# A change to a kernel

A Trainium2 kernel in raw Bass. Each change is traced through the code before it is run; then its result is given, and at the end why.

## The inputs

From the reference program:

~~~python
D_MODEL = 1024
BATCH = 1
SEQ = 256
DEPTH = 2
MEM_LEN = 256
D_FF = 2816
LN_EPS = 1e-5
RMS_EPS = 1e-6
ROPE_THETA = 10000.0
DEEPNORM_ALPHA = (2 * DEPTH) ** 0.25
DEEPNORM_BETA = (8 * DEPTH) ** -0.25
Q_BLOCK = 128
NEG_INF = -1e30
N_BRANCHES = 4
GMLP_CHUNK = 128
GMLP_GROUPS = 4
GMLP_WIDTH = 512
GMLP_GROUP_DIM = GMLP_WIDTH // GMLP_GROUPS
CONV_WIDTH = 512
CONV_K = 3
MLA_HEADS = 8
MLA_Q_RANK = 256
MLA_KV_RANK = 128
MLA_NOPE = 64
MLA_ROPE = 32
MLA_V = 64
NSA_HEADS = 8
NSA_KV_GROUPS = 2
NSA_HPG = NSA_HEADS // NSA_KV_GROUPS
NSA_DIM = 64
NSA_KV_WIDTH = NSA_KV_GROUPS * NSA_DIM
CMP_BLOCK = 32
CMP_STRIDE = 16
SLC_BLOCK = 64
SLC_TOPK = 8
WINDOW = 512
XATTN_HEADS = 4
XATTN_DIM = 128
IN_SPLITS = (GMLP_WIDTH, GMLP_WIDTH,
             CONV_WIDTH, CONV_WIDTH, CONV_WIDTH,
             MLA_Q_RANK, MLA_KV_RANK, MLA_ROPE,
             NSA_HEADS * NSA_DIM) + (NSA_KV_WIDTH,) * 6 + (NSA_HEADS * 3,) + (D_MODEL,) * N_BRANCHES
IN_WIDTH = sum(IN_SPLITS)
def setup_inputs(seed=0):
    out = dict(first_inputs(seed))
    for name, value in second_inputs(seed + 1).items():
        if name != "x":
            out[name + "_2"] = value
    return out
def setup_inputs(seed=0):
    import zlib
    import numpy as np
    out = dict(_drawn_inputs(seed))
    spreads = {}
    factors = {'b_in': 5.232,
     'gmlp_ln_g': 8.0,
     'gmlp_ln_b': 8.0,
     'gmlp_bs': 8.0,
     'mla_qnorm_g': 8.0,
     'mla_kvnorm_g': 8.0,
     'nsa_pe_k': 25.384,
     'nsa_pe_v': 8.0,
     'ple_norm_2': 14.339,
     'gla_gate_bias_2': 3.507,
     'gla_head_norm_2': 3.908,
     'lru_conv_b_2': 3.083,
     'lru_ba_2': 64.0,
     'lru_bx_2': 42.167,
     'hgrn_lb_logits_2': 8.0,
     'hgrn_head_norm_2': 2.842}
    for name, (base, spread) in spreads.items():
        noise = np.random.default_rng([zlib.crc32(name.encode()), seed]).standard_normal(out[name].shape)
        drawn = base * np.exp(spread * noise) if base else spread * noise
        out[name] = __import__('jax').numpy.asarray(drawn.astype(out[name].dtype))
    for name, factor in factors.items():
        out[name] = (out[name] * factor).astype(out[name].dtype)
    return out
~~~

## The kernel

This version passes the check below. Parts that the changes do not touch are left out, as marked.

~~~python
from contextlib import ExitStack
import numpy as np
import concourse.bass as bass
from concourse import mybir
P = 128
F32 = mybir.dt.float32
F32R = mybir.dt.float32r
BF16 = mybir.dt.bfloat16
ACT = mybir.ActivationFunctionType
ALU = mybir.AluOpType
AX = mybir.AxisListType
D = 1024
T = 256
DC = D // P
# ... lines 15 to 19 left out
LN_EPS, RMS_EPS = 1e-5, 1e-6
N_CMP, CMP = 15, 16
NEG = -1e30
Z_QL, Z_KVL, Z_V, Z_KC, Z_VC, Z_MISC, Z_KS, Z_KW, Z_VS, Z_VW, Z_Q = 0, 2, 3, 7, 8, 9, 10, 11, 12, 13, 14
Z_CC, Z_CH, Z_CB, Z_U, Z_N = 18, 22, 26, 30, 34
Z_UP, UP_CHUNKS = 21, 14
Z_GATES = 4 * DC
# ... lines 27 to 46 left out
def count_blocks():
    ffn = 3 * FC
    first = (2 * ffn + Z_N + 3 + Z_GATES + 4 * 4 + DC
# ... lines 50 to 117 left out
    after = (p[None] > p[:, None]) * NEG
# ... lines 119 to 128 left out
    def up(self, key, k=1):
        self.n[key] = self.n.get(key, 0) + k
        return self.value(key)
# ... lines 132 to 141 left out
def build_program(nc, stream, small, table, masks, mix_w, mix_b, wcmp, x_in, mem_in, p_in, out):
# ... lines 143 to 146 left out
    with ctx:
        def sb(name, shape, dt=F32):
            return ctx.enter_context(nc.sbuf_tensor(name, shape, dt))
        def sem(name):
            return ctx.enter_context(nc.semaphore(name))
# ... lines 152 to 154 left out
        X = sb("X", [P, DC, T])
        XHB = sb("XHB", [P, DC, T + 2], F32R)
        XLB = sb("XLB", [P, DC, T + 2], F32R)
        XH, XL = XHB[:, :, 0:T], XLB[:, :, 0:T]
        W8 = sb("W8", [P, DC, T])
        M = sb("M", [P, DC, T])
        Z = sb("Z", [P, Z_N, T])
        G = sb("G", [P, 2, DC, T])
        BH = sb("BH", [P, DC, T], F32R)
        BL = sb("BL", [P, DC, T], F32R)
        O = sb("O", [P, 4, T])
        PR = sb("PR", [P, 2, 512])
        PTS = sb("PTS", [P, 2, 512])
# ... lines 168 to 177 left out
        S3 = sb("S3", [P, 512])
# ... lines 179 to 183 left out
        nm = sb("nm", [P, 2, 2])
        ls = sb("ls", [P, 2, 2])
        rl = sb("rl", [P, 2, 2])
        KC = sb("KC", [P, 2, CMP])
        VCs = sb("VCs", [CMP, P])
        VCB = sb("VCB", [P, 4, P])
        c8 = sb("c8", [P, 6, 8])
# ... lines 191 to 196 stand in the diff
        hi_done, lo_done, block_begun = sem("hi_done"), sem("lo_done"), sem("block_begun")
# ... lines 198 to 203 stand in the diff
        p_split = sem("p_split")
        lam_abs, gate_abs, gate_ln, cum_ready, cum_exp, k_decayed = (sem("lam_abs"), sem("gate_abs"), sem("gate_ln"),
                                                                     sem("cum_ready"), sem("cum_exp"), sem("k_decayed"))
        lconv_done, lconv_hi, lconv_split = sem("lconv_done"), sem("lconv_hi"), sem("lconv_split")
        lam_ready, lru_a, lru_var, lru_sqrt = sem("lam_ready"), sem("lru_a"), sem("lru_var"), sem("lru_sqrt")
        gelu_arg, gelu_tanh, tanh_done = sem("gelu_arg"), sem("gelu_tanh"), sem("tanh_done")
        f_bounded, f_logged, states_done = sem("f_bounded"), sem("f_logged"), sem("states_done")
        o_squared, o_rstd = sem("o_squared"), sem("o_rstd")
        outs_scaled, outs_hi, outs_split = sem("outs_scaled"), sem("outs_hi"), sem("outs_split")
        act_step, dve_step = sem("act_step"), sem("dve_step")
        dve_act, dve_pe, act_dve, act_pe = sem("dve_act"), sem("dve_pe"), sem("act_dve"), sem("act_pe")
        scores_ready, pt_ready, o_ready, o_taken, y_ready = (sem("scores_ready"), sem("pt_ready"), sem("o_ready"),
                                                             sem("o_taken"), sem("y_ready"))
        out_stored, pool_const = sem("out_stored"), sem("pool_const")
        aside_ready, aside_taken = sem("aside_ready"), [sem(f"aside_taken{i}") for i in range(4)]
        lat_sq, lat_rstd, lat_scaled, lat_hi, lat_split = (sem("lat_sq"), sem("lat_rstd"), sem("lat_scaled"), sem("lat_hi"),
                                                           sem("lat_split"))
        v_centred, v_sq, v_rstd, v_normed = (sem("v_centred"), sem("v_sq"), sem("v_rstd"), sem("v_normed"))
        cx_built, kc_copied, vc_copied, kc_roped, q_roped = (sem("cx_built"), sem("kc_copied"), sem("vc_copied"),
                                                             sem("kc_roped"), sem("q_roped"))
        place_built, q_up, kv_up, ws_masked = sem("place_built"), sem("q_up"), sem("kv_up"), sem("ws_masked")
        cs_shifted, cs_exp, cmp_done = sem("cs_shifted"), sem("cs_exp"), sem("cmp_done")
        conv_split, us_split = sem("conv_split"), sem("us_split")
        def col(name, i=0, k=1):
            a = cols[name][0]
            return SM[:, a + i:a + i + k]
# ... lines 230 to 232 left out
        ONES, IDF = tab("ones"), tab("ident")
        QM = Z[:, 0:8, :]
        VM = W8[:, 0:4, :].rearrange("p (a b) t -> p a (b t)", a=2)
        VT = W8[:, 4:8, :].rearrange("p (a b) t -> p a (b t)", a=2)
        KX = O[:, 0:2, :].rearrange("p a (l n) -> p (a l) n", n=CMP)
        VX = O[:, 2:4, :].rearrange("p a (l n) -> p (a l) n", n=CMP)
        KM = M
# ... lines 240 to 245 stand in the diff
        flat = lambda v: v.rearrange("p a t -> p (a t)")
        ROOTS_G = [(S2, S3), (flat(G[:, 0, 0:2, :]), flat(G[:, 0, 2:4, :]))]
        ROOTS_H = [(S2, S3), (flat(O[:, 0:2, :]), flat(O[:, 2:4, :]))]
        def mla_unit(h):
            return dict(q=QM[:, h, :], k=KM[:, h, :], v=lambda kt: VM[:, kt, h * 64:h * 64 + 64], row=64 * (h % 2), width=64,
                        c=h // 2, first=True, last=h % 2 == 1, opens=h % 2 == 0, gate=None, scale=96 ** -0.5, full=False)
        def nsa_unit(u):
# ... lines 253 to 255 left out
            return dict(q=Z[s, Z_Q + c, :], k=Z[s, k, :], v=lambda kt: VSW[:, 2 * br + kt, s], row=64 * g, width=64, c=c,
                        first=False, last=u % 4 == 3, opens=u % 4 == 0, gate=3 * (4 * g + c) + 1 + br, scale=0.125, full=False)
        def cross_unit(h):
            return dict(q=Z[:, 4 + h, :], k=Z[:, h, :], v=lambda kt: Z[:, 8 + 2 * kt:10 + 2 * kt, :].rearrange(
                "p a t -> p (a t)")[:, h * P:h * P + P], row=0, width=P, c=h, first=True, last=True, opens=True, gate=None,
                scale=P ** -0.5, full=True)
        block = ctx.enter_context(nc.Block())
        @block.sync
        def _(sp):
            sp.dma_start(raw[:, 0, :], stream[0]).then_inc(raw_landed[0], 16)
            for h in range(2):
                sp.dma_start(X[:, 4 * h:4 * h + 4, :], x_in[:, 4 * h:4 * h + 4, :]).then_inc(x_landed[h], 16)
# ... lines 268 to 281 left out
        def _(pool):
            pool.memset(ZB[:, :], 0.0).then_inc(pool_const, 1)
            pool.memset(EPS[:, 0:1], LN_EPS).then_inc(pool_const, 1)
# ... lines 285 to 287 left out
            def low(j):
                r, s = j % RAW, j % SPLIT
                pool.tensor_tensor(wl[:, s, 0:512], raw[:, r, 0:512], wh[:, s, 0:512].bitcast(F32), ALU.subtract)
                pool.tensor_tensor(wl[:, s, 512:], raw[:, r, 512:], wh[:, s, 512:].bitcast(F32), ALU.subtract).then_inc(lo_done, 1)
# ... lines 292 to 300 left out
        def _(pe):
            t = Tally()
            t.n.update(block=0, chunk=0)
            def claim():
                m = t.n["chunk"]
                t.up("chunk")
                b = m % RING
                if m >= RING:
                    pe.wait_ge(bank_taken[b], t.value(("round", b)))
                t.up(("round", b))
                return R[:, b, :]
            def weights():
                n = t.n["block"]
                pe.wait_ge(lo_done, t.up("block"))
                return n % SPLIT
            def three(o, w, hi, lo, start, stop, begins=False, end=None):
                i = pe.matmul(o, wh[w], hi, start=start, stop=False, skip_group_check=True)
                if begins:
                    i.then_inc(block_begun, 1)
                pe.matmul(o, wh[w], lo, start=False, stop=False, skip_group_check=True)
                i = pe.matmul(o, wl[w], hi, start=False, stop=stop, skip_group_check=True)
                if end is not None:
                    i.then_inc(end, 1)
            def dense(hi, lo, k_tiles=DC, ready=None, width=T):
                s = weights()
                for j in range(8 // k_tiles):
                    o = claim()
                    for k in range(k_tiles):
                        if ready is not None and j == 0:
                            ready(k)
                        a = (j * k_tiles + k) * P
                        three(o[:, 0:width], (slice(None), s, slice(a, a + P)), hi[:, k, :], lo[:, k, :], k == 0,
                              k == k_tiles - 1, begins=j == 0 and k == 0, end=chunk_ready if k == k_tiles - 1 else None)
            def together(n, hi, lo, ready, width=T, lead=0):
                slots, outs = [], []
# ... lines 336 to 358 left out
            def tokens_major(hi, lo, per=2, tiles=DC, between=None):
# ... lines 360 to 377 left out
            def from_dve(k=1):
                pe.wait_ge(dve_pe, t.up(dve_pe, k))
            def from_act(k=1):
                pe.wait_ge(act_pe, t.up(act_pe, k))
            def taken(m):
                pe.wait_ge(bank_taken[m % RING], m // RING + 1)
            def split_ready(k):
# ... lines 385 to 393 left out
            def need(s, k=1):
                pe.wait_ge(s, t.up(s, k))
# ... lines 396 to 398 left out
            def means(wait):
                o = claim()
                for c in range(DC):
                    wait(c)
                    i = pe.matmul(o[:, 0:T], ONES, X[:, c, :], start=c == 0, stop=c == DC - 1, skip_group_check=True)
                i.then_inc(chunk_ready, 1)
            def ffn(kind, mean=None, lead=0):
                hi, lo, width = (XHB, XLB, T + 2) if kind == "ln" else (XH, XL, T)
# ... lines 407 to 416 left out
                def down(f, end=None, opens=False):
# ... lines 418 to 424 left out
                    for c in range(DC):
                        three(Y[:, c // 2, (c % 2) * T:(c % 2) * T + T], (slice(None), s, slice(c * P, c * P + P)),
                              HH[:, f % 2, :], HL[:, f % 2, :], False, False, begins=c == 0,
                              end=end if c % 2 == 1 else None)
# ... lines 429 to 454 left out
            def norm(n, src, mean, wait=None, centring=None, scaling=None):
                if mean:
                    stats((n, src), wait)
                if centring is not None:
                    centring()
                stats((n, lambda c: W8[:, c, :]), lambda c: from_act())
                if scaling is not None:
                    scaling()
            def scores(u, a):
                S = Y[:, u % 2, :]
                if a["full"]:
                    for tt in range(TT):
                        i = pe.matmul(S[:, tt * T:tt * T + T], a["q"][:, tt * P:tt * P + P], a["k"], start=True, stop=True,
                                      skip_group_check=True)
                else:
                    pe.matmul(S[:, 0:3 * P], IDB[:, :], CAUS[:, :], start=True, stop=False, skip_group_check=True)
                    pe.matmul(S[:, 0:P], a["q"][:, 0:P], a["k"][:, 0:P], start=False, stop=True, skip_group_check=True)
                    i = pe.matmul(S[:, P:3 * P], a["q"][:, P:T], a["k"], start=False, stop=True, skip_group_check=True)
                i.then_inc(scores_ready, 1)
            def turn(u, a):
                from_dve()
                o, p = Y[:, 2, :], PR[:, u % 2, :]
                if a["full"]:
                    pairs = [(0, 0), (256, 128), (128, 256), (384, 384)]
                else:
                    pairs = [(0, 0), (128, 128), (256, 256)]
                for src, dst in pairs:
                    i = pe.transpose(o[:, dst:dst + P], p[:, src:src + P], IDF)
                i.then_inc(pt_ready, 1)
            def values(u, a):
# ... lines 485 to 492 left out
                pt = PTS[:, u % 2, :]
# ... lines 494 to 498 left out
            def attention(units, filler):
                for u in range(len(units) + 2):
                    if u >= 2:
                        turn(u - 2, units[u - 2])
                    if u < len(units):
                        scores(u, units[u])
                        filler(u)
                    if u >= 2:
                        values(u - 2, units[u - 2])
            def scores_pair(u, a, b):
# ... lines 509 to 513 left out
                for x, v in enumerate((a, b)):
                    pe.matmul(S[x][:, P:3 * P], v["q"][:, P:T], v["k"], start=False, stop=True,
                              skip_group_check=True).then_inc(scores_ready, 1)
# ... lines 517 to 552 left out
            def mixer(l):
# ... lines 554 to 568 left out
                def turned(name, srcs):
                    o = spare(name)
                    for j, v in enumerate(srcs):
                        i = pe.transpose(o[:, j * P:j * P + P], v, IDF)
                    i.then_inc(aside_ready, 1)
# ... lines 574 to 590 left out
                def up():
# ... lines 592 to 595 left out
                    for j in range(4):
                        three(claim()[:, 0:T], (slice(None), s, slice(j * P, j * P + P)), BH[:, 2, :], BL[:, 2, :], True, True,
                              begins=j == 0, end=chunk_ready)
                    for tt in range(TT):
# ... lines 600 to 603 left out
                        pe.matmul(o, h, wl[sl], start=False, stop=True).then_inc(chunk_ready, 1)
# ... lines 605 to 619 left out
                def token_mix():
# ... lines 621 to 623 left out
                    for g in range(4):
                        o = spare(f"mix{g}")
                        a = g * P
                        for tt in range(TT):
                            c = slice(tt * P, tt * P + P)
                            pe.matmul(o[:, c], ONES[0:1, :], BSR[:, a:a + P], start=True, stop=False, skip_group_check=True)
                            i = pe.matmul(o[:, c], VT[:, tt, g * P:g * P + P], WS[:, g, :], start=False, stop=True,
                                          skip_group_check=True)
# ... lines 632 to 689 left out
                for u in range(0, 16, 4):
                    units[u]["before"] = lambda c=u // 4: pe.matmul(
                        Y[:, 3, 0:T], VCB[:, c, :], S4[:, 0:T], start=True, stop=False, skip_group_check=True)
                attention_pairs(units, lambda u: dense(XH, XL))
                for b in range(2):
                    from_dve()
                    for _ in range(4):
                        dense(BH[:, 4 * b:4 * b + 4, :], BL[:, 4 * b:4 * b + 4, :], k_tiles=4)
                first = t.n["chunk"]
# ... lines 699 to 712 stand in the diff
                c = mixer0_chunks()
                base = t.n["chunk"]
                spare = lambda name: spare_of("gla", name)
                def evicted(m):
                    pe.wait_ge(bank_taken[(base + m) % RING], (base + m) // RING + 1)
                together(3, XH, XL, split_ready)
                for _ in range(3):
                    dense(XH, XL)
# ... lines 721 to 730 left out
                for j in range(8):
                    three(claim()[:, 0:T], (slice(None), s, slice(j * P, j * P + P)), BH[:, j % 4, :], BL[:, j % 4, :], True, True,
                          begins=j == 0, end=chunk_ready)
# ... lines 734 to 773 left out
                for j in range(2):
                    o = spare(f"ss{j}")
                    need(o_squared)
                    pe.matmul(o, ONES, flat(M[:, 2 * j:2 * j + 2, :]), start=True, stop=True).then_inc(aside_ready, 1)
                dense(XH, XL)
                first = t.n["chunk"]
# ... lines 780 to 783 left out
            def hgrn():
# ... lines 785 to 798 left out
                def outer(j):
                    copied_of("hgrn", f"kt{j}")
                    kv = [spare(f"kv{j}a"), spare(f"kv{j}b")]
                    for m in range(2):
                        for h in range(2):
                            for r in range(2):
                                a, w, k = slice(64 * r, 64 * r + 64), (2 * m + h) * P, (2 * m + h) * P
                                v = (2 * j + h) * P
                                i = pe.matmul(kv[r][:, w:w + P], KT[a, j, k:k + P], V[a, m, v:v + P], start=True, stop=True,
                                              skip_group_check=True)
                                if m == 1 and h == 1:
                                    i.then_inc(aside_ready, 1)
                def read(j):
# ... lines 812 to 814 left out
                    for h in range(2):
                        for n in range(4):
                            a, w = (2 * n + h) * P, h * T + n * 64
                            i = pe.matmul(o[:, w:w + 64], S[:, a:a + P], Z[:, 2 * j + h, n * 64:n * 64 + 64], start=True, stop=True,
                                          skip_group_check=True)
                    i.then_inc(aside_ready, 1)
                def head_sums(j):
                    o = spare(f"ss{j}")
                    need(o_squared)
                    pe.matmul(o, ONES, PR[:, j % 2, :], start=True, stop=True).then_inc(aside_ready, 1)
# ... lines 825 to 865 left out
                first = t.n["chunk"]
# ... lines 867 to 869 left out
                return first
            pe.wait_ge(pool_const, 5)
            xs = lambda c: X[:, c, :]
            ffn("first")
            pe.wait_ge(small_landed, 48)
            from_act()
            for l in range(DEPTH):
                norm(DC, xs, True, lambda c: from_dve())
# ... lines 878 to 890 stand in the diff
                    ffn("ln", lambda c: from_dve())
                else:
                    norm(DC, xs, True, lambda c: from_dve())
            for l in range(DEPTH):
                ffn("rms")
                norm(DC, None, False)
                gla() if l == 0 else hgrn()
                ffn("rms", lead=6)
# ... lines 899 to 909 left out
        def _(act):
            t = Tally()
            t.n.update(hi=0, chunk=0, begun=1)
            def split_next():
                n = t.n["hi"]
                if t.it is None and n >= NB:
                    return
                act.wait_ge(raw_landed[n % RAW], t.up(("raw", n % RAW), 16))
                if n >= SPLIT:
                    act.wait_ge(block_begun, t.up("begun"))
                t.up("hi")
                act.activation(wh[:, n % SPLIT, :], raw[:, n % RAW, :], ACT.Copy).then_inc(hi_done, 1)
            def step(i):
                i.then_inc(act_step, 1)
                act.wait_ge(act_step, t.up(act_step))
            def give_dve(i):
                i.then_inc(act_dve, 1)
                act.wait_ge(act_dve, t.up(act_dve))
            def give_pe(i):
                i.then_inc(act_pe, 1)
                act.wait_ge(act_pe, t.up(act_pe))
            def from_dve(k=1):
                act.wait_ge(dve_act, t.up(dve_act, k))
            def chunk():
                m = t.n["chunk"]
                act.wait_ge(chunk_ready, t.up("chunk"))
                t.up(("round", m % RING))
                return m, R[:, m % RING, :]
            def skip(k):
                for _ in range(k):
                    m = t.n["chunk"]
                    t.up("chunk")
                    t.up(("round", m % RING))
            def take(i, m, wait=True):
                i.then_inc(bank_taken[m % RING], 1)
                if wait:
                    act.wait_ge(bank_taken[m % RING], t.value(("round", m % RING)))
# ... lines 947 to 952 left out
            def need(s, k=1):
                act.wait_ge(s, t.up(s, k))
# ... lines 955 to 959 left out
            def piece(c, gain):
                from_dve()
                give_dve(act.activation(XH[:, c, :], X[:, c, :], ACT.Identity, scale=gain(c)))
                if c % 2 == 1:
                    act.activation(flat(W8[:, c - 1:c + 1, :]), flat(X[:, c - 1:c + 1, :]), ACT.Square).then_inc(x_squared, 1)
# ... lines 965 to 978 left out
            def late_root(eps):
                need(sum_ready)
                step(act.activation(S2[:, 0:T], SQ, ACT.Ln, scale=1.0 / D, bias=EPS[:, eps:eps + 1]))
                give_dve(act.activation(S3[:, 0:T], S2[:, 0:T], ACT.Exp, scale=-0.5))
                act.preload_act_table_set("exp_and_others")
# ... lines 984 to 1034 left out
            def norm(n, src, mean, scale, eps, bias, hi, keep=False, squared=None, made=None):
# ... lines 1036 to 1053 left out
            def softmax(u, a):
                from_dve()
                S, b = Y[:, u % 2, :], u % 2
                cuts = (0, 256, 512) if a["full"] else (0, 128, 384)
                for tt in range(TT):
                    i = act.activation(PR[:, b, cuts[tt]:cuts[tt + 1]], S[:, cuts[tt]:cuts[tt + 1]], ACT.Exp, scale=a["scale"],
                                       bias=nm[:, b, tt:tt + 1], accum_out=ls[:, b, tt:tt + 1])
                    step(i) if tt == 0 else give_dve(i)
            def turned(u, a):
                act.wait_ge(pt_ready, t.up(pt_ready))
                w = 512 if a["full"] else 384
                give_pe(act.activation(PTS[:, u % 2, 0:w], Y[:, 2, 0:w], ACT.Copy))
            def attention(units, filler):
                for u in range(len(units) + 2):
                    if u >= 2:
                        turned(u - 2, units[u - 2])
                    if u < len(units):
                        softmax(u, units[u])
                        filler(u)
# ... lines 1073 to 1086 left out
            def mixer(l):
                def z(c):
                    split_next()
                    m, o = chunk()
                    take(act.activation(Z[:, c, :], o[:, 0:T], ACT.Identity, bias=col(f"b_in{l}", c)), m, wait=False)
# ... lines 1092 to 1095 left out
                ready = lambda name: ready_of(l, name)
                took = lambda i, name: took_of(i, l, name)
                def root(name, at, scale, eps, sem_):
                    o = ready(name)
                    step(act.activation(S2[:, at:at + T], o[:, 0:T], ACT.Ln, scale=scale, bias=EPS[:, eps:eps + 1]))
                    act.activation(S3[:, at:at + T], S2[:, at:at + T], ACT.Exp, scale=-0.5).then_inc(sem_, 1)
                def up():
# ... lines 1103 to 1105 left out
                    for j in range(4):
                        m, o = chunk()
                        act.activation(KM[0:64, 2 * j, :], o[0:64, 0:T], ACT.Copy)
                        take(act.activation(KM[64:128, 2 * j + 1, :], o[64:128, 0:T], ACT.Copy), m, wait=False)
                    for tt in range(TT):
                        m, o = chunk()
                        take(act.activation(VM[:, tt, :], o, ACT.Copy), m, wait=False)
                    o = ready("place")
                    act.activation(KM[64:128, 0:8:2, :], o[64:128, 0:T].unsqueeze(1).to_broadcast([64, 4, T]),
                                   ACT.Copy).then_inc(kv_up, 1)
                    took(act.activation(KM[0:64, 1:8:2, :], o[0:64, 0:T].unsqueeze(1).to_broadcast([64, 4, T]), ACT.Copy), "place")
                def aside(c):
# ... lines 1118 to 1125 left out
                    if c == 7:
                        for j in range(3):
                            act.wait_ge(lat_scaled, 3 * l + j + 1)
                            act.activation(BH[:, j, :], W8[:, j, :], ACT.Copy).then_inc(lat_hi, 1)
# ... lines 1130 to 1162 left out
                def gate(b, c):
# ... lines 1164 to 1166 left out
                    take(act.activation(G[:, b % 2, c, :], o[:, 0:T], ACT.Tanh, scale=0.5, bias=NB_IN[:, j:j + 1]), m, wait=False)
# ... lines 1168 to 1179 left out
                act.dma_start(G[:, 0, :, :], mem_in).then_inc(in_landed, 16)
                for c in range(DC):
                    split_next()
                    if c == 2:
                        act.wait_ge(in_landed, t.up(in_landed, 16))
                        for h in range(2):
                            give_dve(act.activation(BH[:, 4 * h:4 * h + 4, :], G[:, 0, 4 * h:4 * h + 4, :], ACT.Copy))
                skip(DC)
# ... lines 1188 to 1213 stand in the diff
            def piece_hi(j, src):
                need(outs_scaled)
                act.activation(flat(BH[:, 2 * j:2 * j + 2, :]), src, ACT.Copy).then_inc(outs_hi, 1)
            def gla(after):
                c = mixer0_chunks()
                base = t.n["chunk"]
                def column(z, scale=1.0):
                    split_next()
                    plain(Z[:, z, :], scale)
                def twice(z, second, func, **how):
# ... lines 1224 to 1226 left out
                    take(act.activation(second, o[:, 0:T], func, **how), m, wait=False)
# ... lines 1228 to 1242 left out
                act.activation(LC[:, 3, :], LC[:, 3, :], ACT.Ln, bias=EPS[:, 2:3]).then_inc(gate_ln, 1)
                need(lconv_done)
                act.activation(BH[:, 0:4, :], Z[:, 22:26, :], ACT.Copy).then_inc(lconv_hi, 1)
# ... lines 1246 to 1248 left out
                act.activation(e, e, ACT.Ln, bias=EPS[:, 2:3]).then_inc(gate_ln, 1)
# ... lines 1250 to 1276 left out
                for tt in range(TT):
                    m, o = chunk()
                    take(act.activation(flat(Z[:, 26 + 2 * tt:28 + 2 * tt, :]), o, ACT.Copy), m, wait=False)
# ... lines 1280 to 1305 left out
            def hgrn(after):
# ... lines 1307 to 1328 left out
                def values(b):
                    for tt in range(TT):
                        m, o = chunk()
                        v = G[:, 1, :, :].rearrange("p (t b c) k -> p t b (c k)", t=2, b=2)[:, tt, b, :]
                        take(act.activation(v, o, ACT.Copy), m, wait=False)
# ... lines 1334 to 1364 left out
                for c in range(8):
                    split_next()
                    m, o = chunk()
                    take(act.activation(Z[:, 8 + c, :], o[:, 0:T], ACT.Tanh, scale=0.5), m, wait=False)
# ... lines 1369 to 1404 left out
            act.wait_ge(pool_const, 5)
            xs = lambda c: X[:, c, :]
            ffn("first", constants)
            t.up(y_ready, 4)
            for l in range(DEPTH):
                norm(DC, xs, True, 1.0 / D, 0, lambda c: col(f"ln1_b{l}", c), XH, keep=True)
                act.dma_start(WC[:, :, :], wcmp[l]).then_inc(wcmp_landed, 16)
                act.dma_start(WS[:, :, :], mix_w[l]).then_inc(mix_landed, 16)
# ... lines 1413 to 1420 stand in the diff
                if l + 1 < DEPTH:
                    pieces(lambda c: col(f"ln4_g{l}", c), col(f"ln4_b{l}", 0, DC))
                    ffn("ln", eps=0)
                    t.up(y_ready, 4)
                else:
                    norm(DC, xs, True, 1.0 / D, 0, None, None)
            for l in range(DEPTH):
                rms = lambda: norm(DC, xs, False, 1.0 / D, 1, None, XH)
# ... lines 1429 to 1446 left out
                for c in range(DC):
# ... lines 1448 to 1450 left out
                    act.sem_inc(act_dve, 1)
                    t.up(act_dve)
            norm(DC, xs, False, 1.0 / D, 1, None, None)
            for q in range(4):
                act.wait_ge(stored_ready, 2 * q + 2)
                act.dma_start(out[:, 2 * q:2 * q + 2, :], X[:, 2 * q:2 * q + 2, :]).then_inc(out_stored, 16)
            act.wait_ge(out_stored, 64)
        @block.vector
        def _(dve):
            t = Tally()
            t.n.update(chunk=0)
            def step(i):
                i.then_inc(dve_step, 1)
                dve.wait_ge(dve_step, t.up(dve_step))
            def give_act(i):
                i.then_inc(dve_act, 1)
                dve.wait_ge(dve_act, t.up(dve_act))
            def give_pe(i):
                i.then_inc(dve_pe, 1)
                dve.wait_ge(dve_pe, t.up(dve_pe))
            def from_act(k=1):
                dve.wait_ge(act_dve, t.up(act_dve, k))
            def chunk():
                m = t.n["chunk"]
                dve.wait_ge(chunk_ready, t.up("chunk"))
                t.up(("round", m % RING))
                return m, R[:, m % RING, :]
            def skip(k):
                for _ in range(k):
                    m = t.n["chunk"]
                    t.up("chunk")
                    t.up(("round", m % RING))
            def take(i, m):
                i.then_inc(bank_taken[m % RING], 1)
                dve.wait_ge(bank_taken[m % RING], t.value(("round", m % RING)))
            def taken():
                m = t.n["chunk"] - 1
                dve.wait_ge(bank_taken[m % RING], t.value(("round", m % RING)))
# ... lines 1489 to 1493 left out
            def hidden_first(j):
# ... lines 1495 to 1500 left out
                dve.sem_inc(dve_act, 1)
# ... lines 1502 to 1564 left out
            def late_root(eps):
                from_act()
                y, u = S3[:, 0:T], Y[:, 3, 0:T]
                step(stt(u, SQ, D * eps, y, ALU.add, ALU.mult))
                step(stt(u, u, -0.5 / D, y, ALU.mult, ALU.mult))
                step(stt(y, u, 1.5, y, ALU.add, ALU.mult))
            def entry_ln(gain, bias):
# ... lines 1572 to 1595 left out
            def need(s, k=1):
                dve.wait_ge(s, t.up(s, k))
            def give(i, s):
                i.then_inc(s, 1)
                dve.wait_ge(s, t.up(s))
            def roots(stage, j, buffers, o2, gain):
                need(o_rstd)
                o = ready_of(stage, f"ss{j}")
                y, width = buffers[j % 2][1][:, 0:512], 128 if stage == "gla" else 512
# ... lines 1605 to 1637 left out
            def norm(n, src, mean, scale, eps, gain, bias, hi, lo, between=0, behind=0):
# ... lines 1639 to 1671 left out
            def softmax(u, a):
                dve.wait_ge(scores_ready, t.up(scores_ready))
                S, b = Y[:, u % 2, :], u % 2
                cuts = (0, 256, 512) if a["full"] else (0, 128, 384)
                for tt in range(TT):
                    step(dve.tensor_reduce(mx[:, b, tt:tt + 1], S[:, cuts[tt]:cuts[tt + 1]], AX.X, ALU.max))
                give_act(ts_(nm[:, b, :], mx[:, b, :], -a["scale"], None, ALU.mult))
            def normalise(u, a):
                b = u % 2
                cuts = (0, 256, 512) if a["full"] else (0, 128, 384)
                from_act()
                step(dve.reciprocal(rl[:, b, :], ls[:, b, :]))
                if a["gate"] is not None:
                    step(tt_(rl[:, b, :], rl[:, b, :], GT[:, :, a["gate"]], ALU.mult))
                for tt in range(TT):
                    v = PR[:, b, cuts[tt]:cuts[tt + 1]]
                    i = ts_(v, v, rl[:, b, tt:tt + 1], None, ALU.mult)
                    step(i) if tt == 0 else give_pe(i)
            def attention(units, filler):
# ... lines 1691 to 1713 left out
            def split(hi, lo, src):
                step(dve.tensor_copy(hi, src))
                give_pe(tt_(lo, src, hi.bitcast(F32), ALU.subtract))
# ... lines 1717 to 1719 left out
            def mixer(l):
# ... lines 1721 to 1724 left out
                ready = lambda name: ready_of(l, name)
# ... lines 1726 to 1806 left out
                dve.sem_inc(q_up, 1)
                skip(UP_CHUNKS - 8 + Z_N - Z_UP - 1)
                heads = lambda tt: PR[:, 0, tt * P:tt * P + P].rearrange("p (h n) -> p h n", n=CMP)
                for tt in range(TT):
# ... lines 1811 to 1817 left out
                    dve.sem_inc(cs_shifted, 1)
# ... lines 1819 to 1827 left out
                dve.sem_inc(cmp_done, 1)
# ... lines 1829 to 1866 left out
                dve.sem_inc(dve_act, 1)
# ... lines 1868 to 1871 left out
                dve.sem_inc(dve_pe, 1)
                t.up(dve_pe)
                split(BH[:, 4:8, :], BL[:, 4:8, :], O[:, :, :])
                taken()
                merge(2)
                merge(3)
                for c in range(DC):
                    from_act()
                    give_pe(stt(XL[:, c, :], M[:, c, :], 0.5, XH[:, c, :].bitcast(F32), ALU.mult, ALU.subtract))
                for h in range(2):
                    v = slice(4 * h, 4 * h + 4)
# ... lines 1883 to 1892 stand in the diff
                def evicted(m):
                    dve.wait_ge(bank_taken[(base + m) % RING], (base + m) // RING + 1)
                ready = lambda name: ready_of("gla", name)
                took = lambda i, name: took_of(i, "gla", name)
                lam, half_a, half_x, lam_e, gain = (LC[:, r, :] for r in range(5))
                give(stt(lam_e, col("lam", 0, 4), -1.0, col("lam", 0, 4), ALU.mult, ALU.max), lam_abs)
                ts_(lam, col("lam", 0, 4), 0.0, None, ALU.min)
                ts_(half_a, col("lru_ba", 0, 4), 0.5, None, ALU.mult)
# ... lines 1901 to 1909 left out
                dve.sem_inc(lconv_done, 1)
# ... lines 1911 to 1951 left out
                dve.sem_inc(states_done, 1)
# ... lines 1953 to 1962 left out
                def heads(j):
# ... lines 1964 to 1986 left out
            def hgrn(after):
# ... lines 1988 to 1990 left out
                gain, total = LC[:, 4, 1:2], c8[:, 0:4, :].rearrange("p a b -> p (a b)")
# ... lines 1992 to 2025 left out
                def states(j):
# ... lines 2027 to 2040 left out
                    dve.sem_inc(states_done, 1)
# ... lines 2042 to 2085 left out
            xs = lambda c: X[:, c, :]
            ffn("first")
            dve.wait_ge(small_landed, 48)
            for l in range(DEPTH):
                ln = lambda i: norm(DC, xs, True, 1.0 / D, LN_EPS, lambda c: col(f"ln{i}_g{l}", c),
                                    lambda c: col(f"ln{i}_b{l}", c), XH, XL)
                def late_ln_ffn(i):
                    gain, bias = lambda c: col(f"ln{i}_g{l}", c), lambda c: col(f"ln{i}_b{l}", c)
                    entry_ln(gain, col(f"ln{i}_b{l}", 0, DC))
                    ffn("ln", gain=gain, bias=bias)
                    add_y(ALPHA, give_pe)
                if l == 0:
                    add_y(ALPHA, give_pe)
                ln(1)
# ... lines 2100 to 2108 stand in the diff
                    late_ln_ffn(4)
                else:
                    norm(DC, xs, True, 1.0 / D, LN_EPS, lambda c: col(f"ln4_g{l}", c), lambda c: col(f"ln4_b{l}", c), None, None)
            for l in range(DEPTH):
                for c in range(DC):
                    piece_of_x(c, lambda c: col(f"ffn_g{l}_0", c))
                def rms(gain, behind=0):
                    norm(DC, xs, False, 1.0 / D, RMS_EPS, lambda c: col(gain, c), None, XH, XL, behind=behind)
# ... lines 2117 to 2153 left out
def chunk_blocks(w):
    k, n = w.shape
    t = w.reshape(k // P, P, n // P, P).transpose(2, 0, 1, 3).reshape(-1, 8, P, P)
    return t.transpose(0, 2, 1, 3).reshape(-1, P, 1024)
def token_blocks(w):
    return w.reshape(4, 2, P, 512).transpose(0, 2, 1, 3).reshape(4, P, 1024)
# ... lines 2160 to 2167 left out
def pack_stream(a):
    parts = []
    for l in range(DEPTH):
# ... lines 2171 to 2177 left out
            rope = run(r, 32) + run(r + 16, 16) + run(r, 16)
            idx += nope + rope if h % 2 == 0 else rope + nope
        parts.append(chunk_blocks(a["mla_wuq"][l][:, idx]))
        kv = a["mla_wukv"][l].reshape(P, 8, 2, 64).transpose(0, 2, 1, 3).reshape(1, P, 1024)
        parts += [kv, zb[Z_UP + 1:]]
        gates = w[:, Z_N * P:]
        half = 2 * D
        parts += [chunk_blocks(gates[:, :half]), chunk_blocks(a["gmlp_wout"][l]), chunk_blocks(a["conv_wout"][l]),
# ... lines 2186 to 2192 stand in the diff
        for i in range(2):
            parts.append(ffn_blocks(a["ffn_w1_2"][l, i], a["ffn_w3_2"][l, i], a["ffn_w2_2"][l, i]))
            if i:
                parts += [chunk_blocks(a["ple_proj_2"][l]), chunk_blocks(a["ple_gate_2"][l])]
            elif l == 0:
                w = a["m0_w_in_2"][0]
                part = lambda s, n, w=w: w[:, s:s + n]
                lr = columns_of(w, np.r_[1536:1552, [-1] * 112])
# ... lines 2201 to 2271 left out
~~~

## The check

Each version is built for the chip and then run in the instruction-level simulator with its race detector on. The run must end, and the outputs must be finite and agree with the reference within bounds. A version can fail by a data race, a semaphore race, a deadlock, NaN or inf, wrong values, a read of memory that it has not written, or a refusal by the build. The simulator fills memory that was never written with NaN and refuses most reads of bytes that still belong to an earlier tile.

## Change 1, to the kernel above

~~~diff
--- before.py
+++ after.py
@@ -191,6 +191,7 @@
         LB = sb("LB", [P, 3, DC])
         LC = sb("LC", [P, 5, 4])
         BB = sb("BB", [P, 2, 2])
+        BQ = sb("BQ", [P, 4])
         Y = ctx.enter_context(nc.psum_tensor("Y", [P, 4, 512], F32))
         R = ctx.enter_context(nc.psum_tensor("R", [P, RING, 512], F32))
         raw_landed = [sem(f"raw_landed{i}") for i in range(RAW)]
@@ -198,6 +199,8 @@
         chunk_ready = sem("chunk_ready")
         bank_taken = [sem(f"bank_taken{i}") for i in range(RING)]
         small_landed, x_landed, wcmp_landed = sem("small_landed"), [sem("x_landed0"), sem("x_landed1")], sem("wcmp_landed")
+        x_scaled, x_final, head_ready, head_hi, head_split, head_taken = (sem("x_scaled"), sem("x_final"), sem("head_ready"),
+                                                                           sem("head_hi"), sem("head_split"), sem("head_taken"))
         x_squared, sq_added, sum_ready = sem("x_squared"), sem("sq_added"), sem("sum_ready")
         lb_shifted, lb_exp, stored_ready = sem("lb_shifted"), sem("lb_exp"), sem("stored_ready")
         mix_landed, in_landed = sem("mix_landed"), sem("in_landed")
@@ -240,6 +243,7 @@
         BSR = PTS[0:1, 1, :]
         WC = G[:, :, :, :].rearrange("p a c t -> p a (c t)")
         HH, HL = BH, BL
+        HEADS = [Y[:, b, 0:T] for b in (3, 0, 3, 1)]
         SQ = Y[:, 3, T:2 * T]
         EB = M
         HID = W8
@@ -699,14 +703,59 @@
                 for c in range(DC):
                     dense(XH, XL, ready=split_ready if c == 0 else None)
                 return first
+            def value_head(u, a):
+                o, pt = HEADS[u], PTS[:, u % 2, :]
+                if u == 2:
+                    pe.wait_ge(head_taken, t.n.get("heads", 0) + 1)
+                pe.matmul(o, a["v"](0), pt[:, 0:T], start=True, stop=False, skip_group_check=True)
+                pe.matmul(o, a["v"](1), pt[:, T:2 * T], start=False, stop=True, skip_group_check=True).then_inc(head_ready, 1)
             def cross():
-                together(3, XH, XL, split_ready)
-                dense(XH, XL)
+                dense(XHB, XLB, ready=split_ready, width=T + 2)
+                need(sq_added, 3)
+                for c in range(2):
+                    i = pe.matmul(SQ, ONES, W8[:, c, :], start=c == 0, stop=c == 1, skip_group_check=True)
+                i.then_inc(sum_ready, 1)
+                for _ in range(3):
+                    dense(XHB, XLB, width=T + 2)
+                units = [cross_unit(h) for h in range(4)]
+                def between(b):
+                    from_act()
+                    if b == 3:
+                        from_act()
+                    if b >= 2:
+                        turn(b - 2, units[b - 2])
+                    scores(b, units[b])
+                v = t.n["chunk"]
+                tokens_major(BH, BL, between=between)
+                taken(v)
+                taken(v + 1)
+                value_head(0, units[0])
                 from_act()
-                attention([cross_unit(h) for h in range(4)], lambda u: None)
-                from_dve()
+                turn(2, units[2])
+                value_head(1, units[1])
                 first = t.n["chunk"]
-                for _ in range(4):
+                slots, outs = [], []
+                for _ in range(2):
+                    slots.append(weights())
+                    outs += [claim(), claim()]
+                def out_head(h):
+                    need(head_split)
+                    for j, o in enumerate(outs):
+                        a = ((j % 2) * 4 + h) * P
+                        w = (slice(None), slots[j // 2], slice(a, a + P))
+                        three(o[:, 0:T], w, BH[:, h, :], BL[:, h, :], h == 0, h == 3, begins=(j, h) in ((0, 0), (2, 3)),
+                              end=chunk_ready if h == 3 else None)
+                out_head(0)
+                from_act()
+                turn(3, units[3])
+                value_head(2, units[2])
+                out_head(1)
+                from_act()
+                value_head(3, units[3])
+                t.up("heads", 4)
+                out_head(2)
+                out_head(3)
+                for _ in range(2):
                     dense(BH, BL, k_tiles=4)
                 return first
             def gla():
@@ -878,13 +927,9 @@
                 first = mixer(l)
                 from_dve()
                 dense(BH, BL)
-                def mem_keys():
+                means(lambda c, f=first: taken(f + c))
+                for _ in range(3):
                     dense(BH, BL)
-                    dense(BH, BL)
-                def mem_values():
-                    dense(BH, BL)
-                    tokens_major(BH, BL)
-                norm(DC, xs, True, lambda c, f=first: taken(f + c), centring=mem_keys, scaling=mem_values)
                 first = cross()
                 ffn("ln", lambda c, f=first: taken(f + c))
                 if l + 1 < DEPTH:
@@ -1188,26 +1233,54 @@
             def mem_key(c):
                 split_next()
                 plain(Z[:, c, :])
-            def mem_squared(c):
-                if c == 3 or c == 7:
-                    mem_key(1 + c // 4)
-            def mem_made(c):
-                if c == 1:
-                    mem_key(3)
-                if c in (2, 3, 5, 7):
-                    split_next()
-            def cross():
+            def query_pieces(gain, bias):
+                act.preload_act_table_set("natural_log_exp_and_others")
+                give_dve(act.activation(XHB[:, :, T:T + 2], bias.unsqueeze(2).to_broadcast([P, DC, 2]), ACT.Copy))
+                skip(1)
+                for c in range(DC):
+                    piece(c, gain)
+                    if c in (2, 5, 7):
+                        mem_key(1 + (c + 1) // 3 - 1 if c < 7 else 3)
+            def cross(bias):
+                units = [cross_unit(h) for h in range(4)]
+                split_next()
+                late_root(0)
+                split_next()
+                for c in range(4):
+                    from_dve()
+                    give_pe(act.activation(Z[:, 4 + c, :], Z[:, 4 + c, :], ACT.Identity, bias=BQ[:, c:c + 1]))
+                    if c % 2 == 1:
+                        split_next()
+                skip(4)
+                def shifted(c):
+                    need(x_scaled)
+                    act.activation(X[:, c, :], X[:, c, :], ACT.Identity, bias=bias(c)).then_inc(x_final, 1)
+                def head(u):
+                    need(head_ready)
+                    act.activation(BH[:, u, :], HEADS[u], ACT.Copy).then_inc(head_hi, 1)
+                for c in range(4):
+                    shifted(c)
+                split_next()
+                softmax(0, units[0])
+                split_next()
+                for c in range(4, 8):
+                    shifted(c)
+                softmax(1, units[1])
+                split_next()
+                turned(0, units[0])
+                softmax(2, units[2])
+                split_next()
                 for tt in range(TT):
                     m, o = chunk()
                     take(act.activation(Z[:, 8 + 2 * tt:10 + 2 * tt, :].rearrange("p a t -> p (a t)"), o, ACT.Copy), m, wait=False)
-                for c in range(4):
-                    split_next()
-                    m, o = chunk()
-                    i = act.activation(Z[:, 4 + c, :], o[:, 0:T], ACT.Copy)
-                    take(i, m)
-                act.sem_inc(act_pe, 1)
-                t.up(act_pe)
-                attention([cross_unit(h) for h in range(4)], lambda u: None)
+                turned(1, units[1])
+                softmax(3, units[3])
+                head(0)
+                turned(2, units[2])
+                head(1)
+                turned(3, units[3])
+                head(2)
+                head(3)
                 for _ in range(4):
                     split_next()
                 skip(DC)
@@ -1413,8 +1486,8 @@
                 act.dma_start(BSR, mix_b[l]).then_inc(mix_landed, 16)
                 mixer(l)
                 mem_key(0)
-                norm(DC, xs, True, 1.0 / D, 0, lambda c: col(f"ln2_b{l}", c), XH, squared=mem_squared, made=mem_made)
-                cross()
+                query_pieces(lambda c: col(f"ln2_g{l}", c), col(f"ln2_b{l}", 0, DC))
+                cross(lambda c: col(f"ln2_b{l}", c))
                 pieces(lambda c: col(f"ln3_g{l}", c), col(f"ln3_b{l}", 0, DC))
                 ffn("ln", eps=0)
                 t.up(y_ready, 4)
@@ -1883,10 +1956,36 @@
                     from_act()
                     i = tt_(BL[:, v, :], G[:, 0, v, :], BH[:, v, :].bitcast(F32), ALU.subtract)
                 give_pe(i)
-            def cross():
-                skip(4)
-                attention([cross_unit(h) for h in range(4)], lambda u: None)
-                split(BH[:, 0:4, :], BL[:, 0:4, :], O[:, :, :])
+            def cross(gain):
+                skip(3)
+                for c in range(4):
+                    m, o = chunk()
+                    step(tt_(Z[:, 4 + c, :], o[:, 0:T], S3[:, 0:T], ALU.mult))
+                    take(dve.tensor_copy(BQ[:, c:c + 1], o[:, T:T + 1]), m)
+                    dve.sem_inc(dve_act, 1)
+                    t.up(dve_act)
+                step(dve.tensor_copy(SQ, S3[:, 0:T]))
+                for c in range(DC):
+                    give(stt(X[:, c, :], X[:, c, :], gain(c), SQ, ALU.mult, ALU.mult), x_scaled)
+                skip(2)
+                units = [cross_unit(h) for h in range(4)]
+                def head(u):
+                    need(head_hi)
+                    i = tt_(BL[:, u, :], HEADS[u], BH[:, u, :].bitcast(F32), ALU.subtract)
+                    give(i, head_split)
+                    dve.sem_inc(head_taken, 1)
+                softmax(0, units[0])
+                softmax(1, units[1])
+                normalise(0, units[0])
+                normalise(1, units[1])
+                softmax(2, units[2])
+                normalise(2, units[2])
+                softmax(3, units[3])
+                head(0)
+                normalise(3, units[3])
+                for u in range(1, 4):
+                    head(u)
+                need(x_final, DC)
             def gla(after):
                 c = mixer0_chunks()
                 base = t.n["chunk"]
@@ -2100,9 +2199,9 @@
                 mixer(l)
                 add_chunks(ALPHA)
                 skip(1)
-                norm(DC, xs, True, 1.0 / D, LN_EPS, lambda c: col(f"ln2_g{l}", c), lambda c: col(f"ln2_b{l}", c), XH, XL,
-                     between=2, behind=3)
-                cross()
+                gain = lambda c: col(f"ln2_g{l}", c)
+                entry_ln(gain, col(f"ln2_b{l}", 0, DC))
+                cross(gain)
                 add_chunks(ALPHA)
                 late_ln_ffn(3)
                 if l + 1 < DEPTH:
@@ -2186,7 +2285,7 @@
                   chunk_blocks(gates[:, half:]), chunk_blocks(a["mla_wout"][l])]
         rows = np.concatenate([np.r_[64 * c:64 * c + 64, 64 * (4 + c):64 * (4 + c) + 64] for c in range(4)])
         parts += [chunk_blocks(a["nsa_wout"][l][rows]), chunk_blocks(a["w_o"][l])]
-        parts += [chunk_blocks(a["xattn_wk"][l]), token_blocks(a["xattn_wv"][l]), chunk_blocks(a["xattn_wq"][l]),
+        parts += [chunk_blocks(a["xattn_wk"][l]), chunk_blocks(a["xattn_wq"][l]), token_blocks(a["xattn_wv"][l]),
                   chunk_blocks(a["xattn_wo"][l])]
         parts.append(ffn_blocks(a["ffn2_w1"][l], a["ffn2_w3"][l], a["ffn2_w2"][l]))
     for l in range(DEPTH):
~~~

### Trace

Step 1. Hunks in order.
- `BQ` [P,4] is a new SBUF tensor.
- Six new semaphores: `x_scaled, x_final, head_ready, head_hi, head_split, head_taken`.
- `HEADS` names Y banks 3, 0, 3, 1, columns 0:T.
- PE `value_head` and `cross` are rewritten: queries at width T+2, a square sum in `SQ`, scores between the value blocks, output heads spread over four ring banks.
- PE layer loop: `norm` becomes `means` plus three key blocks.
- ACT: `query_pieces` and `cross(bias)` replace `norm`, `mem_squared`, `mem_made` and the old `cross`.
- DVE: `cross(gain)` is new, and `entry_ln` replaces `norm`.
- Host: `xattn_wq` now comes before `xattn_wv`.

Step 2. Weight blocks against the stream. PE consumes key 1+3, query 1+3, value 4 (`tokens_major`), output 2+2, sixteen in all. The stream holds wk 4, wq 4, wv 4, wo 4 in that order. ACT splits: `mem_key(0)` 1, three in `query_pieces`, four up to c=3, four around the softmaxes, four at the end: sixteen. The old code had 1+2+1+4+4+4, also sixteen. The key indices are c=2→1, c=5→1+2-1=2, c=7→3, so each key is evicted once.

Step 3. Does PE wait for a split that ACT issues too late? Number the blocks 0 to 15 and let L be the splits in hand before `mem_key(0)`. Blocks 12 and 13 are claimed before `out_head(0)`, while ACT issues its last four splits only after `head(3)`, which needs `out_head(1)` to have run. ACT has issued up to 11+L by then, so L≥2 is needed. The removed `together(3, ...)` held blocks 8 to 10 when ACT had split up to 8+L, and needed L≥2 as well, provided `together` takes its three weights at once, as its `slots` list suggests. The forward condition is that split n waits for block n-SPLIT+1 to begin. With the largest lead, split 8+L waits for block 8 after `shifted(3)`, 9+L for block 9 after `softmax(0)`, 10+L for block 10 after `softmax(1)`, 11+L for block 11 after `softmax(2)`. Block 10 needs at most `turn(0)`, which needs only `normalise(0)`; block 11 needs at most `turned(0)` and `normalise(1)`, both earlier than `softmax(2)` finishes. No cycle appears.

Step 4. `block_begun` in the interleaved output: `begins=... in ((0, 0), (2, 3))`. Block 13 is marked begun at j=2, h=3, after j=0 and j=1 have made their h=3 reads of block 12's slot. Matmuls complete in program order, so a split that refills block 12's slot is safe. Two increments serve two blocks.

Step 5. Chunk counts. PE: key, mean, three keys, four queries, two values, eight outputs. ACT: `mem_key(0)`, `skip(1)`, three keys, `skip(4)`, two values, `skip(DC)`. DVE: `skip(1)`, the mean inside `entry_ln` (left out), `skip(3)`, four, `skip(2)`, eight in `add_chunks`. They agree. The four banks claimed for `outs` follow chunks whose takers, DVE for queries and ACT for values, do not depend on the outputs.

Step 6. `act_pe`. ACT gives 4 for queries and 4 for `turned`. PE takes 1, 1, 1, 2 in `between`, then 1, 1, 1: eight. `between(2)` holds query 2 by count 3; `between(3)` takes query 3 and `turned(0)`. The sixth is `turned(1)`, the seventh `turned(2)`, the eighth `turned(3)`, each before the `value_head` that reads its PTS slot. `dve_pe` is four from `normalise`, four in `turn`; the old closing `split` and PE `from_dve` leave together.

Step 7. Y banks. `scores(2)` rewrites bank 0 after `turn(0)` has waited for `normalise(0)`, itself after the exponential of unit 0. `scores(3)` and bank 1 follow likewise. Head 1 goes into bank 0 after `turn(2)` waited for `normalise(2)`; head 3 into bank 1 after `turn(3)`. Bank 2 is rewritten only after the previous `turned`. Head 0 enters bank 3 while `SQ` sits in its other half: the DVE reads `SQ` eight times, each closed by `give(..., x_scaled)`, before `softmax(0)`, so `turn(0)` orders them. Head 2 rewrites bank 3 after `pe.wait_ge(head_taken, t.n.get("heads", 0) + 1)`: 1, then 5 in layer 1. The DVE increments it after waiting for its subtraction, which followed ACT's copy by `head_hi`. So both readers are finished.

Step 8. Buffers PR, PTS, ls. `softmax(2)` on ACT overwrites PR slot 0 after `turned(0)`, whose `pt_ready` comes from the transposes that read it. `turned(2)` overwrites PTS slot 0 after `turn(2)`, queued behind `value_head(0)`; `turned(3)` follows `value_head(1)`. `ls` slot 0 is rewritten only after `normalise(0)`. BH and BL receive heads only after `head_ready`, behind the last value matmul reading the memory there.

Step 9. DVE and ACT order. DVE runs softmax 0, 1, normalise 0, 1, softmax 2, normalise 2, softmax 3, head 0, normalise 3. ACT runs softmax 3 before `head(0)`, so the DVE's wait for `head_hi` ends once `value_head(0)` has run, and that needs `turned(0)`, `turn(1)` and the value evictions, all ahead of ACT's `head(0)`. PE then stops at `out_head(0)` for `head_split` 1, given before normalise 3; `turn(3)` follows. No closed chain.

Step 10. Query arithmetic. The moving operand is X·gain with the bias in columns T:T+2. DVE forms o·S3 in Z, copies o[:,T:T+1] to BQ, waits on both, then signals; ACT adds BQ per partition. That equals W(g·x·rstd)+W·b. BQ is written before its first read. Each vector instruction has one PSUM tensor input, including `stt(X, X, gain, SQ)`, which is why S3 is copied into `SQ`.

Step 11. Who puts the rstd into S3 for the DVE? ACT calls `late_root(0)`, but the new DVE `cross` has no visible `late_root` or `from_act` for it. The body of `entry_ln` is left out. The DVE's `ffn` is called without an eps while ACT's takes one, and `late_root(eps)` stands directly before `entry_ln`, which suits a call inside `entry_ln`. This cannot be closed from the print. If the call were absent, S3 would be read unordered and `act_dve` would be one off.

Step 12. The residual. `x_scaled` 8 is met by eight ACT waits, then `x_final` 8 by `need(x_final, DC)` before `add_chunks`. XH, the squares and XL read X before `SQ` can exist, through `sq_added`. The lower bias columns of XLB are also left to `entry_ln`, which receives that bias.

Step 13. Accumulation groups: the four output chunks sit in separate banks, each opened at h==0; heads open with start=True in banks with no other open group. `cross_unit` gives v as [keys, dims], and `turn` places key tile 0 in PTS columns 0:T, matching `value_head`.

Step 14. No fault is found in the printed lines. The riskiest access is head 2 over head 0 in bank 3, closed by the `head_taken` wait. The remaining doubt is the unseen `entry_ln` and the numbering of `between`; a slip there would most likely show as a data race. A pass is the forecast.

Verdict before the run: it passes the check (chance of passing: 73 in 100).

### Result

The version passed the check. It also gave the right result on a Trainium2 chip.

## Why change 1 passed

A near version failed with a data race:

~~~text
PsumBankConflict: PSUM bank conflict (core 0): PE WRITE(Y) and the earlier Activation READ(Y) both use PSUM bank 2, partitions 0-31, and nothing orders them: the earlier instruction is Activation instruction #469 and engine PE is only synchronized with Activation instructions through #467.
Prior Instruction I-17254 : ACT Activation wait:S[pt_ready]>=25 out=[dt.float32@PTS_set:[[1024, 128], [1, 512]]] in=[dt.float32@Y_set+1024:[[2048, 128], [1, 512]], 0, 1, 0] func=ActivationFunctionType.Copy  update:S[act_pe]++1
[cut]
~~~

From that version to this one:

~~~diff
--- before.py
+++ after.py
@@ -705,5 +705,4 @@
                 return first
             def value_head(u, a):
-                from_act()
                 o, pt = HEADS[u], PTS[:, u % 2, :]
                 if u == 2:
@@ -721,7 +720,9 @@
                 units = [cross_unit(h) for h in range(4)]
                 def between(b):
+                    from_act()
+                    if b == 3:
+                        from_act()
                     if b >= 2:
                         turn(b - 2, units[b - 2])
-                    from_act()
                     scores(b, units[b])
                 v = t.n["chunk"]
@@ -730,4 +731,5 @@
                 taken(v + 1)
                 value_head(0, units[0])
+                from_act()
                 turn(2, units[2])
                 value_head(1, units[1])
@@ -745,7 +747,9 @@
                               end=chunk_ready if h == 3 else None)
                 out_head(0)
+                from_act()
                 turn(3, units[3])
                 value_head(2, units[2])
                 out_head(1)
+                from_act()
                 value_head(3, units[3])
                 t.up("heads", 4)
@@ -2282,5 +2286,5 @@
         rows = np.concatenate([np.r_[64 * c:64 * c + 64, 64 * (4 + c):64 * (4 + c) + 64] for c in range(4)])
         parts += [chunk_blocks(a["nsa_wout"][l][rows]), chunk_blocks(a["w_o"][l])]
-        parts += [chunk_blocks(a["xattn_wk"][l]), token_blocks(a["xattn_wv"][l]), chunk_blocks(a["xattn_wq"][l]),
+        parts += [chunk_blocks(a["xattn_wk"][l]), chunk_blocks(a["xattn_wq"][l]), token_blocks(a["xattn_wv"][l]),
                   chunk_blocks(a["xattn_wo"][l])]
         parts.append(ffn_blocks(a["ffn2_w1"][l], a["ffn2_w3"][l], a["ffn2_w2"][l]))
~~~

PE's `turn` always writes bank 2 (`Y[:, 2, :]`), and ACT's `turned` reads that bank, so `turn(u)` must wait for `turned(u-1)`. `pt_ready` orders them only one way; `act_pe` must bring the order back. Four query counts come first, so `turned(0)` to `turned(3)` are counts 5 to 8. Here `if b == 3:` adds the second `from_act()`, so `turn(1)` starts at 5; the `from_act()` before `turn(2)` gives 6 and before `turn(3)` gives 7.

The near version took its count after `turn` in `between` and at the head of `value_head`: `turn(1)` ran at 3, `turn(2)` at 5, `turn(3)` at 6. The message shows an ACT copy of bank 2, 512 columns wide, into PTS slot 0, with PE synchronized only through #467 and the copy #469. The width makes it a cross unit and slot 0 an even one; the pair is likely `turned(0)` against `turn(1)`. The rule comes from the message and a skill page: two engines on one bank and quadrant need an order, and on the chip a collision is an error with wrong data.

The near version also still had the `xattn_wv` blocks before `xattn_wq`, which its message does not concern.

The trace in hindsight. The forecast was right. Step 6 decided it: 5 `act_pe` counts by `between(3)`, 8 in all, recounted and correct, with step 7's "Bank 2 is rewritten only after the previous `turned`". Step 10 is false in its reason for the copy: `S3` is an SBUF tensor, so `stt` on `X` and `S3` would have no PSUM input and would keep to the limit without it, and the print does not say why `S3` is copied into `SQ`. Step 1 also calls `value_head` rewritten, though the diff only adds it; neither slip bears on the forecast. Step 11 rested on the left-out body of `entry_ln`, step 3 on `together` and on where `tokens_major` calls `between`, and step 12 in part on `entry_ln`; the pass settles for the simulator that the root reaches `S3` and that the splits keep up. Step 14 named bank 3 as riskiest, closed rightly by `head_taken`; the place that broke nearby is bank 2, which its doubt about "the numbering of `between`" touched.

To carry over. When a pipeline's waits on one counting semaphore are moved, number every increment and check the count reached before each rewrite of a single shared PSUM bank, not only before each read of the copied data.
